# A change to a kernel

A Trainium2 kernel in raw Bass. Each change is traced through the code before it is run; then its result is given, and at the end why.

## The inputs

From the reference program:

~~~python
D_MODEL = 1024
BATCH = 1
SEQ = 128
DEPTH = 2
DEC_BATCH = 1
DEC_SEQ = 1024
PAST_LEN = 128
GRID_W = 64
CHUNK = 64
Q_BLOCK = 128
CONV_W = 3
EPS = 1e-6
GDN_HEADS = 4
GDN_DK = 128
GDN_DV = 128
GDN_WIDTH = GDN_HEADS * GDN_DV
N_HEADS = 8
KV_HEADS = 2
HEAD_DIM = 64
GROUP = N_HEADS // KV_HEADS
ATTN_WIDTH = N_HEADS * HEAD_DIM
KV_WIDTH = KV_HEADS * HEAD_DIM
ATTN_SCALE = HEAD_DIM ** -0.5
ROT_AXIS = HEAD_DIM // 2
ROPE_BASE = 10000.0
SSM_HEADS = 16
SSM_HEAD_DIM = 64
D_INNER = SSM_HEADS * SSM_HEAD_DIM
SSM_GROUPS = 2
SSM_STATE = 128
SSM_XBC = D_INNER + 2 * SSM_GROUPS * SSM_STATE
IN_SPLITS = (3 * GDN_WIDTH, GDN_WIDTH, 2 * GDN_HEADS, 2 * GDN_HEADS,
             ATTN_WIDTH, KV_WIDTH, KV_WIDTH, ATTN_WIDTH,
             SSM_XBC, D_INNER, 2 * SSM_HEADS,
             3 * D_MODEL)
IN_WIDTH = sum(IN_SPLITS)
kernel_name = 'hybrid_gdn_gqa_ssd_prefix_dit_step'
~~~

The reference program's inputs, by name, type and shape:

~~~text
x_prompt: float32 [1, 128, 1024]
x_sample: float32 [1, 1024, 1024]
cache_k: float32 [1, 2, 128, 2, 64]
cache_v: float32 [1, 2, 128, 2, 64]
state_gdn: float32 [1, 2, 2, 4, 128, 128]
state_ssm: float32 [1, 2, 2, 16, 64, 128]
c: float32 [1, 1024]
c_ctx: float32 [1024]
norm_w: float32 [2, 1024]
w_mod: float32 [2, 1024, 3072]
b_mod: float32 [2, 3072]
w_in: float32 [2, 1024, 9008]
gdn_conv_w: float32 [2, 3, 1536]
gdn_a_log: float32 [2, 2, 4]
gdn_dt_bias: float32 [2, 2, 4]
gdn_norm_w: float32 [2, 128]
attn_q_norm: float32 [2, 64]
attn_k_norm: float32 [2, 64]
ssm_conv_w: float32 [2, 3, 1536]
ssm_conv_b: float32 [2, 1536]
ssm_a_log: float32 [2, 2, 16]
ssm_dt_bias: float32 [2, 2, 16]
ssm_d: float32 [2, 16]
ssm_norm_w: float32 [2, 1024]
w_branch_a: float32 [2, 512, 1024]
w_branch_b: float32 [2, 512, 1024]
w_branch_c: float32 [2, 1024, 1024]
w_out: float32 [2, 1024, 1024]
final_norm_w: float32 [1024]
~~~

## The kernel

This version passes the check below. Parts that the changes do not touch are left out, as marked.

~~~python
from contextlib import ExitStack
import numpy as np
import concourse.bass as bass
from concourse import mybir
ALU = mybir.AluOpType
ACT = mybir.ActivationFunctionType
F32 = mybir.dt.float32
F32R = mybir.dt.float32r
AX_X = mybir.AxisListType.X
P = 128
DEPTH = 2
D_MODEL = 1024
# ... lines 13 to 15 left out
T = SAMPLE + PROMPT
NT = T // P
NS = SAMPLE // P
# ... lines 19 to 21 left out
SH, SP_, SG, SN = 16, 64, 2, 128
# ... lines 23 to 25 left out
THIRD = T // 3
# ... lines 27 to 42 left out
SOLVE = 32
C_ID, C_TRI, C_STRICT, C_ONE, C_NEG = 0, 1, 3, 5, 6
NC_ = 8
# ... lines 46 to 70 left out
def over(ap, n):
    return ap.unsqueeze(2).broadcast_to([ap.shape[0], ap.shape[1], n])
def again(ap, n):
    return ap.unsqueeze(1).broadcast_to([ap.shape[0], n, ap.shape[1]])
def backbone_kernel(nc, A, O, table, rope_table):
    with ExitStack() as ctx:
        sem_of = {}
        def sem(name):
            if name not in sem_of:
                sem_of[name] = ctx.enter_context(nc.semaphore(name))
            return sem_of[name]
        def dram(name, shape):
            return nc.dram_tensor(name, shape, F32, kind="Internal").ap()
# ... lines 84 to 89 stand in the diff
        adiag_d = dram("adiag_d", [2, P, SOLVE * SOLVE])
        adiag_p_d = dram("adiag_p_d", [2, 16, SOLVE * SOLVE])
        xy_d = dram("xy_d", [2, P, 2, SOLVE * SOLVE])
        xy_p_d = dram("xy_p_d", [2, 16, 2, SOLVE * SOLVE])
        base = 16512
        top = [base]
        def fixed(name, shape, dt=F32):
            size = int(np.prod(shape[1:])) * 4
            t = nc.alloc_sbuf_tensor_at(name, shape, dt, offset=top[0])
            top[0] += (size + 31) // 32 * 32
            return t
# ... lines 101 to 104 left out
        def place(r, name, shape, dt=F32):
            size = (int(np.prod(shape[1:])) * 4 + 31) // 32 * 32
            assert r[1] + size <= r[2], (name, r, size)
            t = nc.alloc_sbuf_tensor_at(name, shape, dt, offset=r[1])
            r[1] += size
            return t
        def fresh(r):
            return [r[0], r[0], r[2]]
        cst = fixed("cst", [P, NC_, P])
# ... lines 114 to 120 left out
        rows = fixed("rows", [P, 96])
# ... lines 122 to 124 left out
        dt_ = fixed("dt_", [P, NT, 2, SH])
        logd = fixed("logd", [P, NT, 2, 20])
        cum = fixed("cum", [P, 2, NT, 20])
        tot = fixed("tot", [P, 2, NT, 20])
        e_cum = fixed("e_cum", [P, 2, NT, 20])
        e_tot = fixed("e_tot", [P, 2, NT, 20])
        e_rest = fixed("e_rest", [P, 2, NT, 20])
        neg_e = fixed("neg_e", [P, 2, NT, GH])
        dt_rest = fixed("dt_rest", [P, 2, NT, SH])
        stat = fixed("stat", [P, 32])
        minus_half = fixed("minus_half", [P, 16])
        plus_half = fixed("plus_half", [P, GH])
        r_tok = fixed("r_tok", [P, NT])
        ACTV = region(2 * KT * T * 4)
        MRG = region(KT * T * 4)
        WT = region(6 * KT * GW * 4)
        EV = region(229344 - top[0])
# ... lines 142 to 163 left out
        at_tmp = list(a)
        tmp = place(a, "tmp", [P, T])
        vec_in = place(a, "vec_in", [P, P])
# ... lines 167 to 180 stand in the diff
        a = fresh(ACTV)
        xs = [[place(a, f"xs{d}{n}", [P, 1280]) for n in range(2)] for d in range(2)]
        c_t = [[place(a, f"c_t{d}{n}", [P, SG, P]) for n in range(2)] for d in range(2)]
        s_ssm = [place(a, f"s_ssm{d}", [P, D_MODEL]) for d in range(2)]
        s_kept = [place(a, f"s_kept{d}", [P, D_MODEL]) for d in range(2)]
        x_in = [place(a, f"x_in{d}", [P, SH, SP_]) for d in range(2)]
        y_tmp = [place(a, f"y_tmp{d}", [P, D_MODEL]) for d in range(2)]
# ... lines 188 to 237 left out
        half = ACTV[0] + 4 * T * 4
# ... lines 239 to 242 left out
        half = ACTV[0] + 12 * T * 4
# ... lines 244 to 266 left out
        x_tok = [place(a, f"x_tok{n}", [P, D_MODEL]) for n in range(2)]
        x_blk = [place(a, f"x_blk{n}", [P, KT, P]) for n in range(2)]
        f_gain = place(a, "f_gain", [P, D_MODEL])
        rows_wide = place(a, "rows_wide", [P, D_MODEL])
        rows_in = place(a, "rows_in", [P, P])
        dec = {}
        a = fresh(ACTV)
        for n in ("pre", "neg", "low", "e_abs", "e_low", "u", "s", "s2", "poly", "soft"):
# ... lines 275 to 280 stand in the diff
        PSUM = ctx.enter_context(nc.psum_tensor("PSUM", [P, 4096], F32))
        def bank(n, width=512, at=0):
            return PSUM[:, 512 * n + at:512 * n + at + width]
        def acc(b):
            return PSUM[:, 1536 * b:1536 * b + 1536].rearrange("p (c n) -> p c n", n=512)[:, :, 0:THIRD]
        def thirds(x):
            return x.rearrange("p (c n) -> p c n", n=THIRD)
        ident = cst[:, C_ID]
        ones = cst[:, C_ONE]
        block = ctx.enter_context(nc.Block())
        phase_done = sem("phase_done")
        waits_held = sem("waits_held")
        cst_in = sem("cst_in")
# ... lines 294 to 313 left out
        n_t = sem("n_t")
        n_h = sem("n_h")
        dt_loaded = sem("dt_loaded")
# ... lines 317 to 328 stand in the diff
        transposed = sem("transposed")
        squared = sem("squared")
        sums_made = sem("sums_made")
# ... lines 332 to 336 left out
        out_ready = sem("out_ready")
        tile_stored = sem("tile_stored")
        row_made = sem("row_made")
        row_out = sem("row_out")
# ... lines 341 to 390 left out
        tile_in = [sem(f"tile_in{i}") for i in range(2)]
# ... lines 392 to 443 left out
        def nth(l, t, k, of):
            return (l * of + k) * NT + t
        def loaded(l, p, i, k):
            return ((l * 5 + k) * (5 - p) + i + 1) * 16
# ... lines 448 to 486 left out
        def multiply_group(pe, l, n, p, m, kt, x_hi, x_lo):
            pe.wait_ge(w_ready[p], split_count(l, m) + 2)
            for b in range(2):
                pe.wait_ge(acc_free[b], l * NG + n + 1)
                for c in range(3):
                    lo, hi = c * THIRD, (c + 1) * THIRD
                    dst = bank(3 * b + c, THIRD)
# ... lines 494 to 507 left out
        def _(sp):
            sp.dma_start(cst[:], table.rearrange("p (c n) -> p c n", n=P)).then_inc(cst_in, 16)
            sp.dma_start(rope[:], rope_table.rearrange("p (t a d) -> p t a d", t=NT, a=2)).then_inc(cst_in, 16)
            sp.dma_start(rows_in[0:8], A["c"].rearrange("b (k p) -> (b k) p", p=P)).then_inc(cst_in, 16)
            sp.dma_start(rows_in[8:16], A["c_ctx"].rearrange("(k p) -> k p", p=P)).then_inc(cst_in, 16)
            sp.dma_start(rows_in[16:24], A["final_norm_w"].rearrange("(k p) -> k p", p=P)).then_inc(cst_in, 16)
            xsm = A["x_sample"].rearrange("b t d -> (b t) d")
            for t in range(NT):
                if t >= 2:
                    sp.wait_ge(tok_turned, t - 1)
                src = xsm[t * P:(t + 1) * P] if t < NS else A["x_prompt"].rearrange("b t d -> (b t) d")
                sp.dma_start(x_tok[t % 2][:], src).then_inc(tok_in[t % 2], 16)
            first_barrier(sp)
            with sp.Fori(0, DEPTH) as l:
# ... lines 522 to 531 left out
                for kind, pairs, col, _ in PROJ_RUNS:
# ... lines 533 to 535 left out
                        sp.dma_start(w_raw[1][:, :, P:P + 32], win[:, :, DT_COL:DT_COL + 32]).then_inc(dt_loaded, 16)
                    else:
                        groups(sp, base, 2 * pairs, lambda n, p, m, j: load_group(
# ... lines 539 to 548 stand in the diff
                def xt_store(t, p):
                    sp.wait_ge(out_ready, nth(l, t, 0, 1) + 1)
                    sp.dma_start(ssm_tok_d[t], xt[p][:]).then_inc(tile_stored, 16)
                    sp.wait_ge(tile_stored, nth(l, t, 0, 1) * 16 + 16)
                    sp.sem_inc(waits_held, 1)
                xin_load(0, 0)
                xin_load(1, 1)
                with sp.Fori(0, 3) as i:
# ... lines 557 to 586 left out
                def z_loads(buf, blk, n_blk, k):
                    def load(t, p):
                        sp.dma_start(buf[p][:], proj_d[blk:blk + n_blk, :, cols(t)].rearrange("k p t -> p k t")).then_inc(tile_in[p], 16)
# ... lines 590 to 616 left out
                def g_store(t):
                    p = t % 2
                    sp.wait_ge(gp_kk, l * NT + t + 1)
                    for d in range(2):
                        for c in range(4):
                            at = slice(c * SOLVE, (c + 1) * SOLVE)
                            src = g_out[p][at, 6 * d].rearrange("p (h t) -> p h t", t=P)[:, :, at]
                            dst = adiag_d[d, c * 32 + t * 4:c * 32 + t * 4 + 4] if t < NS else adiag_p_d[d].rearrange("(h c) n -> c h n", c=4)[c]
# ... lines 625 to 650 left out
                def inverse_loads(t):
                    for d in range(2):
                        tt = tile_of(t, d)
                        for c in range(4):
                            at = slice(c * SOLVE, (c + 1) * SOLVE)
                            src = xy_d[d, c * 32 + tt * 4:c * 32 + tt * 4 + 4] if tt < NS else xy_p_d[d, 4 * c:4 * c + 4]
# ... lines 657 to 713 left out
            for t in range(NT + 2):
# ... lines 715 to 718 left out
                if t >= 2:
                    sp.wait_ge(f_y, t - 1)
                    u = t - 2
                    dst = O["y_sample"].rearrange("b t d -> (b t) d")[u * P:(u + 1) * P] if u < NS else O["y_prompt"].rearrange("b t d -> (b t) d")
# ... lines 723 to 726 left out
        def _(pe):
# ... lines 728 to 743 left out
            with pe.Fori(0, DEPTH) as l:
# ... lines 745 to 750 left out
                for g in range(6):
# ... lines 752 to 758 left out
                    if g == 1:
# ... lines 760 to 764 left out
                        pe.transpose(bank(0, NV), vec_in[0:NV], ident[0:NV, 0:NV]).then_inc(vec_t, 1)
# ... lines 766 to 779 left out
                last.then_inc(decay_prod, 1)
                pe.wait_ge(decay_term, l * 3 + 2)
                for d in range(2):
                    pe.matmul(bank(1 + d, 180), cst[:, C_TRI + d], logd[:, :, d], start=True, stop=True)
                    last = pe.matmul(bank(3 + d, 180), ones, logd[:, :, d], start=True, stop=True)
                last.then_inc(decay_prod, 1)
                pe.wait_ge(decay_term, l * 3 + 3)
                pe.transpose(bank(5, P)[0:72], cum_g[:].rearrange("p t d h -> p (t d h)"), ident)
# ... lines 788 to 837 stand in the diff
                    for b in range(8):
                        last = pe.transpose(PSUM[:, d * 2048 + b * P:d * 2048 + (b + 1) * P], s_io[d][:, b], ident)
                    last.then_inc(ssm_prod[d], 1)
                def ssm_step(t, p, i):
                    for d in range(2):
                        before_ = l * 22 + (10 if isinstance(t, int) else t + 1)
# ... lines 844 to 885 left out
                for t in range(NT):
# ... lines 887 to 889 left out
                    for d in range(2):
                        for h in range(GH):
                            dst = bank(5 + d, P, h * P)
# ... lines 893 to 1027 left out
                def scores(t, u, h):
# ... lines 1029 to 1033 left out
                    for col, width, at in spans:
                        dst = PSUM[:, 1536 * s + at:1536 * s + at + width]
# ... lines 1036 to 1047 left out
                def attn(t, u, key_tiles, first=False):
                    n, nk = l * NT + t, len(key_tiles)
                    for h in range(AH):
# ... lines 1051 to 1062 left out
                        for j in range(nk):
                            dst = bank(6, P, j * P) if j < 4 else PSUM[:, 1536 * s + j * P:1536 * s + (j + 1) * P]
# ... lines 1065 to 1101 left out
        def _(act):
# ... lines 1103 to 1110 left out
            with act.Fori(0, DEPTH) as l:
                for at, name in ((V_NORM, "norm_w"), (V_BMOD, "b_mod"), (V_SBIAS, "ssm_conv_b"),
                                 (V_SNORM, "ssm_norm_w"), (V_GNORM, "gdn_norm_w")):
                    src = A[name][l].rearrange("(k p) -> k p", p=P)
# ... lines 1115 to 1117 left out
                for at, name in ((0, "gdn_a_log"), (8, "ssm_a_log"), (40, "gdn_dt_bias"), (48, "ssm_dt_bias")):
                    src = A[name][l].rearrange("d h -> (d h)")
# ... lines 1120 to 1148 left out
                act.activation(coef[:, :, 4:20], rows[:, 8:40].rearrange("p (d h) -> p d h", d=2), ACT.Exp).then_inc(coef_e, 1)
                barrier(act, l, 0)
                base, stored, conv, th = G_PROJ, 0, 0, 0
                for kind, pairs, col, _ in PROJ_RUNS:
                    def body(n, p, m, j, kind=kind, st=stored, cv=conv, tq=th):
                        for b in range(2):
                            act.wait_ge(acc_ready[b], acc_done(l, n, b))
                            if kind.startswith("conv"):
                                act.activation(thirds(conv_in[b][:, 1:1 + 2 * THIRD]), acc(b)[:, 0:2], ACT.Copy)
                                act.activation(conv_in[b][:, 1 + 2 * THIRD:1 + SAMPLE], acc(b)[:, 2, 0:THIRD - PROMPT], ACT.Copy)
                                act.activation(conv_in[b][:, SAMPLE + 2:T + 2], acc(b)[:, 2, THIRD - PROMPT:THIRD], ACT.Copy).then_inc(acc_free[b], 1)
# ... lines 1160 to 1162 left out
                            elif kind == "kv_small" and j == 1:
                                act.activation(thirds(wide[b][0:32]), acc(b)[0:32], ACT.Copy).then_inc(acc_free[b], 1)
                            else:
                                act.wait_ge(leave_free[b], l * 35 + j + (st + 1))
                                if kind == "silu":
                                    act.activation(thirds(leave[b][:, 0:T]), acc(b), ACT.Tanh, scale=0.5).then_inc(th_ready[b], 1)
                                else:
                                    f, sc = (ACT.Tanh, 0.5) if kind == "tanh" else (ACT.Copy, 1.0)
                                    act.activation(thirds(leave[b][:, 0:T]), acc(b), f, scale=sc).then_inc(leave_ready[b], 1)
# ... lines 1172 to 1183 left out
                act.activation(dec["e_abs"][:], dec["neg"][:], ACT.Exp)
                act.activation(dec["e_low"][:], dec["low"][:], ACT.Exp).then_inc(decay_exp, 1)
                act.wait_ge(decay_term, l * 3 + 3)
# ... lines 1187 to 1215 stand in the diff
                    act.activation(s_ssm[d][:], PSUM[:, d * 2048:d * 2048 + 1024], ACT.Copy).then_inc(state[d], 1)
                for d in range(2):
                    act.wait_ge(ssm_prod[d], l * 20 + 20)
                    act.activation(s_io[d][:], PSUM[:, d * 2048:d * 2048 + 1024].rearrange("p (b n) -> p b n", n=P), ACT.Copy).then_inc(ssm_s_out, 1)
                barrier(act, l, 4)
                def y_copy(t, p, i):
                    act.activation(y_st[p][:], y_acc[:, t], ACT.Copy).then_inc(y_copied, 1)
                def ssm_post(t, p, i):
# ... lines 1224 to 1227 left out
                    if not is_tile(t, NT - 2) and not is_tile(t, NT - 1):
                        act.activation(y_st[p][:], y_acc[:, t + 2], ACT.Copy).then_inc(y_copied, 1)
                    act.wait_ge(scaled, nth(l, t, 0, 4) + 1)
                    act.activation(b_hi[:, :, cols(t)], yzw[p][:], ACT.Copy).then_inc(hi_made, 1)
# ... lines 1232 to 1243 left out
                for t in range(NT):
# ... lines 1245 to 1254 left out
                    act.activation(g_sq[:], PSUM[:, 0:1024].rearrange("p (h d) -> p h d", d=GD), ACT.Square).then_inc(squared, 1)
# ... lines 1256 to 1263 left out
                def take(t, d, what, n, at, buf, first, step, scale):
                    act.wait_ge(g_mm[d], made(l, t, what))
                    for rs, cs in at:
                        width = cs.stop - cs.start
                        src = bank(n).rearrange("p (h t) -> p h t", t=P)
                        src = src[rs, :, cs] if what in ("T5", "Y5") else src[rs, :, 0:width]
# ... lines 1270 to 1313 left out
                def attn_prep(t, p, i):
# ... lines 1315 to 1317 left out
                    act.activation(q_stack[:, t], PSUM[:, 1024:2048].rearrange("p (h t) -> p h t", t=P), ACT.Copy).then_inc(a_q, 1)
# ... lines 1319 to 1321 left out
                def attn(t, u, nk):
                    n, ns = l * NT + t, l * NS + t
                    width = nk * P
                    for h in range(AH):
# ... lines 1326 to 1331 left out
                        if nk > 1:
                            act.wait_ge(at_t[1], ns * AH + h + 1)
                            act.activation(prob_t[s][:, 4:9], PSUM[:, 1536 * s + 512:1536 * s + T].rearrange("p (j t) -> p j t", t=P), ACT.Copy).then_inc(at_c[1], 1)
                    act.wait_ge(gated, nth(l, t, 2, 3) + 1)
                    act.activation(b_hi[:, 0:4, cols(t)], o_bz[:], ACT.Copy).then_inc(hi_made, 1)
# ... lines 1337 to 1342 left out
                for k in range(KT):
                    act.activation(b_hi[:, k], merged[:, k], ACT.Copy).then_inc(m_hi, 1)
                barrier(act, l, 14)
            for t in range(NT):
# ... lines 1347 to 1351 left out
                act.activation(rows_wide[:], PSUM[:, 1024 * (t % 2):1024 * (t % 2) + 1024], ACT.Square,
                               accum_out=stat[:, 16 + t:17 + t]).then_inc(f_sq, 1)
        @block.gpsimd
        def _(pool):
            for b in range(2):
                pool.sem_inc(leave_free[b], 1)
                pool.sem_inc(wide_free[b], 1)
            pool.memset(minus_half[:], -0.5)
            pool.memset(plus_half[:], 0.5)
            for t in range(NT):
                pool.wait_ge(first_c, t + 1)
                pool.sem_inc(waits_held, 1)
                pool.dma_start(x_d[:, :, cols(t)].rearrange("k p t -> p k t"), x_blk[t % 2][:]).then_inc(x_out[t % 2], 16)
            pool.wait_ge(x_out[0], 80)
            pool.wait_ge(x_out[1], 64)
            first_barrier(pool)
            with pool.Fori(0, DEPTH) as l:
# ... lines 1369 to 1372 left out
                for kind, pairs, col, blk in PROJ_RUNS:
                    at = SAMPLE + 1 if kind.startswith("conv") else SAMPLE
                    def body(n, p, m, j, at=at, blk=blk, st=stored):
                        for b in range(2):
                            pool.wait_ge(leave_ready[b], l * 35 + j + (st + 1))
                            pool.sem_inc(waits_held, 1)
# ... lines 1379 to 1381 left out
                            pool.sem_inc(leave_free[b], 1)
                    if kind == "kv_small":
                        body(base, 0, base // 2, 0)
                    else:
                        groups(pool, base, 2 * pairs, body)
# ... lines 1387 to 1419 stand in the diff
                        tt = t if isinstance(t, int) or d == 0 else (NS - 1) - t
                        pool.wait_ge(scan_in[d][p], scan_loaded(l, p, 2 * i + 2))
                        pool.sem_inc(waits_held, 1)
                        pool.wait_ge(state[d], l * 22 + (10 if isinstance(t, int) else t + 1))
                        pool.sem_inc(waits_held, 1)
                        pool.tensor_tensor(x_in[d][:], xs[d][p][:, 0:D_MODEL].rearrange("p (h q) -> p h q", q=SP_), over(dt_rest[:, d, tt], SP_), ALU.mult).then_inc(ssm_side[d], 1)
                        pool.tensor_tensor(s_kept[d][:].rearrange("p (h q) -> p h q", q=SP_), s_ssm[d][:].rearrange("p (h q) -> p h q", q=SP_), over(e_tot[:, d, tt, 4:20], SP_), ALU.mult).then_inc(ssm_side[d], 1)
                tiles(pool, ssm_step)
                barrier(pool, l, 4)
                def ssm_post(t, p, i):
# ... lines 1430 to 1432 left out
                    pool.tensor_tensor(yzw[p][:], yz[p][:], over(vec[:, V_SNORM:V_SNORM + 8], P), ALU.mult).then_inc(scaled, 1)
# ... lines 1434 to 1443 left out
                pool.sem_inc(g_clear, 1)
# ... lines 1445 to 1510 left out
        def _(dve):
# ... lines 1512 to 1524 left out
            with dve.Fori(0, DEPTH) as l:
# ... lines 1526 to 1572 left out
                for kind, pairs, col, blk0 in PROJ_RUNS:
                    def body(n, p, m, j, kind=kind, st=stored, cv=conv, tq=th):
                        for b in range(2):
                            if kind.startswith("conv"):
# ... lines 1577 to 1585 left out
                                dve.scalar_tensor_tensor(out, conv_in[b][:, 2:T + 3], tap(2), out, ALU.mult, ALU.add).then_inc(conv_mid[b], 1)
                                dve.wait_ge(th_ready[b], l * 20 + j + (tq + 1))
                                dve.scalar_tensor_tensor(leave[b][:, 0:T + 1], leave[b][:, 0:T + 1], 1.0, out, ALU.add, ALU.mult).then_inc(leave_ready[b], 1)
                            elif kind == "silu":
                                dve.wait_ge(th_ready[b], l * 20 + j + (tq + 1))
                                dve.scalar_tensor_tensor(thirds(leave[b][:, 0:T]), thirds(leave[b][:, 0:T]), 1.0, acc(b), ALU.add, ALU.mult).then_inc(leave_ready[b], 1)
# ... lines 1592 to 1604 left out
                        groups(dve, base, 2 * pairs, body)
                    stored += 1 if kind == "kv_small" else 2 * pairs
                    conv += 2 * pairs if kind.startswith("conv") else 0
# ... lines 1608 to 1614 stand in the diff
                dve.tensor_tensor(D["pre"][:, :, 8:48], pre_ps[:, :, 8:48], again(rows[:, 40:80], NT), ALU.add)
                dve.drain()
                dve.tensor_scalar(D["neg"], D["pre"], -1.0, None, ALU.mult)
# ... lines 1618 to 1621 left out
                dve.tensor_scalar(D["u"], D["e_abs"], 2.0, None, ALU.add)
# ... lines 1623 to 1637 left out
                dve.scalar_tensor_tensor(D["soft"], D["poly"], 2.0, D["u"], ALU.mult, ALU.add)
                dve.tensor_scalar(D["s"], D["e_abs"], 1.0, None, ALU.add)
# ... lines 1640 to 1642 left out
                dve.tensor_tensor(beta[:].rearrange("p t d h -> p t (d h)"), D["e_low"][:, :, 0:8], D["s"][:, :, 0:8], ALU.mult)
                dve.tensor_copy(dt_[:].rearrange("p t d h -> p t (d h)"), D["soft"][:, :, 16:48])
                for d in range(2):
# ... lines 1646 to 1698 stand in the diff
                    if isinstance(t, int):
                        for d in range(2):
                            dve.memset(s_ssm[d][:], 0.0).then_inc(state[d], 1)
                    for d in range(2):
                        tt = t if isinstance(t, int) or d == 0 else (NS - 1) - t
                        dve.wait_ge(ssm_prod[d], l * 20 + t * 2 + 2)
                        dve.sem_inc(waits_held, 1)
                        dve.tensor_tensor(y_tmp[d][:].rearrange("p (h q) -> p h q", q=SP_), PSUM[:, 2048 * d:2048 * d + 1024].rearrange("p (h q) -> p h q", q=SP_),
                                          over(e_cum[:, d, tt, 4:20], SP_), ALU.mult)
                        dve.wait_ge(ssm_prod[d], l * 20 + t * 2 + 3)
                        dve.sem_inc(waits_held, 1)
                        dve.wait_ge(ssm_side[d], n * 2 + 2)
                        dve.tensor_tensor(s_ssm[d][:], s_kept[d][:], PSUM[:, 2048 * d + 1024:2048 * d + 2048], ALU.add).then_inc(state[d], 1)
# ... lines 1712 to 1715 left out
                def gate_y(t, p, i):
                    dve.wait_ge(tile_in[p], loaded(l, p, i, 1))
                    dve.wait_ge(transposed, nth(l, t, 1, 5) + 1)
                    dve.tensor_tensor(yz[p][:], PSUM[:, 2048 * p:2048 * p + 1024].rearrange("p (k t) -> p k t", t=P), z_c[p][:], ALU.mult).then_inc(gated, 1)
                def ssm_post(t, p, i):
# ... lines 1721 to 1726 left out
                    dve.tensor_tensor(b_lo[:, :, cols(t)], yzw[p][:], b_hi[:, :, cols(t)].bitcast(F32), ALU.subtract).then_inc(lo_made, 1)
# ... lines 1728 to 1730 left out
                dve.tensor_scalar(stat[:, 0:NT], stat[:, 0:NT], 1.0 / D_MODEL, 4 * EPS, ALU.mult, ALU.add).then_inc(n_ms, 1)
# ... lines 1732 to 1799 left out
                for s, rs, d in ((0, slice(0, P), 0), (1, slice(0, P), 1), (2, slice(0, 32), 0), (2, slice(32, 64), 1)):
                    dst = u_sol[rs, s].rearrange("p (i j) -> p j i" if d else "p (j i) -> p j i", i=SOLVE)
# ... lines 1802 to 1812 left out
                for s, rs, d in ((0, slice(0, P), 0), (1, slice(0, P), 1), (2, slice(0, 32), 0), (2, slice(32, 64), 1)):
                    scale = over(bk2_p[rs, s], SOLVE) if d else again(bk2_p[rs, s], SOLVE)
# ... lines 1815 to 2003 left out
~~~

## The check

Each version is built for the chip and then run in the instruction-level simulator with its race detector on. The run must end, and the outputs must be finite and agree with the reference within bounds. A version can fail by a data race, a semaphore race, a deadlock, NaN or inf, wrong values, a read of memory that it has not written, or a refusal by the build. The simulator fills memory that was never written with NaN and refuses most reads of bytes that still belong to an earlier tile.

## Change 1, to the kernel above

~~~diff
--- before.py
+++ after.py
@@ -84,6 +84,7 @@
         x_d = dram("x_d", [KT, P, T])
         proj_d = dram("proj_d", [NB_PROJ, P, T])
         ssm_tok_d = dram("ssm_tok_d", [NT, P, 1280])
+        ssmrow_d = dram("ssmrow_d", [NT, 2, 2 * SH, P])
         gdn_tile_d = dram("gdn_tile_d", [NT, P, 7, 512])
         cumrow_d = dram("cumrow_d", [2 * NT * GH, P])
         betarow_d = dram("betarow_d", [2, NT * GH, P])
@@ -167,14 +168,14 @@
         a = fresh(ACTV)
         xin = [place(a, f"xin{n}", [P, 12, P]) for n in range(2)]
         xt = [place(a, f"xt{n}", [P, 1280]) for n in range(2)]
-        after = place(a, "after", [P, SH, P])
-        before = place(a, "before", [P, SH, P])
-        e_ssm = place(a, "e_ssm", [P, SH, P])
-        w_f = place(a, "w_f", [P, SH, P])
+        e_ssm = [place(a, f"e_ssm{d}", [P, SH, P]) for d in range(2)]
+        w_ssm = [place(a, f"w_ssm{d}", [P, SH, P]) for d in range(2)]
         a2 = fresh(WT)
-        w_b = place(a2, "w_b", [P, SH, P])
-        x_dt = [place(a2, f"x_dt{n}", [P, SH, SP_]) for n in range(2)]
-        d_x = place(a2, "d_x", [P, SH, SP_])
+        s_row = [place(a2, f"s_row{d}", [34, SH, P], F32R) for d in range(2)]
+        s_col = [place(a2, f"s_col{d}", [34, P], F32R) for d in range(2)]
+        head_of = place(a2, "head_of", [32, SH])
+        x_dt = [[place(a2, f"x_dt{n}{d}", [P, SH, SP_]) for d in range(2)] for n in range(2)]
+        d_x = [place(a2, f"d_x{n}", [P, SH, SP_]) for n in range(2)]
         cb = [place(a2, f"cb{n}", [P, 2, SG, P]) for n in range(2)]
         a = fresh(MRG)
         y_acc = place(a, "y_acc", [P, NT, D_MODEL])
@@ -275,6 +276,8 @@
             dec[n] = place(a, f"dec_{n}", [P, NT, 48])
         r_diag = place(at_tmp, "r_diag", [P, NT, P])
         rest = place(a, "rest", [P, 2, NT, 20])
+        ssm_hl = place(a, "ssm_hl", [P, NT, 2, 2, SH], F32R)
+        ssm_rows = place(a, "ssm_rows", [P, 5, P], F32R)
         cum_g = place(a, "cum_g", [P, NT, 2, GH])
         beta_g = place(a, "beta_g", [P, 2, NT, GH])
         row_sb = place(a, "row_sb", [2 * NT * GH, 3, P])
@@ -317,12 +320,14 @@
         decay_prod = sem("decay_prod")
         decay_term = sem("decay_term")
         decay_exp = sem("decay_exp")
-        sp_prod = sem("sp_prod")
-        sp_fwd = sem("sp_fwd")
-        sp_bwd = sem("sp_bwd")
+        s_in = [sem(f"s_in{i}") for i in range(2)]
+        sp_d = sem("sp_d")
         sp_e = sem("sp_e")
+        sp_cb = sem("sp_cb")
+        sp_w = sem("sp_w")
+        sp_dx = sem("sp_dx")
+        sp_y = sem("sp_y")
         sp_yd = sem("sp_yd")
-        sp_y = sem("sp_y")
         states_out = sem("states_out")
         y_copied = sem("y_copied")
         y_ss_read = sem("y_ss_read")
@@ -539,10 +544,14 @@
                             sp, l, p, m, win[:, :, bass.ds(j * GW + col, GW)]))
                     base += 2 * pairs
                 barrier(sp, l, 1)
-                sp.wait_ge(row_made, l + 1)
+                sp.wait_ge(row_made, l * 2 + 1)
                 sp.dma_start(cumrow_d, row_sb[:, 0]).then_inc(row_out, 16)
                 sp.dma_start(betarow_d.rearrange("d r n -> r d n"), row_sb[0:NT * GH, 1:3]).then_inc(row_out, 16)
-                sp.wait_ge(row_out, l * 32 + 32)
+                sp.wait_ge(row_made, l * 2 + 2)
+                flat_rows = ssmrow_d.rearrange("t d r n -> (t d r) n")
+                sp.dma_start(flat_rows[0:512].rearrange("(c p) n -> p c n", p=P), ssm_rows[:, 0:4].bitcast(F32)).then_inc(row_out, 16)
+                sp.dma_start(flat_rows[512:576], ssm_rows[0:64, 4].bitcast(F32)).then_inc(row_out, 16)
+                sp.wait_ge(row_out, l * 64 + 64)
                 barrier(sp, l, 2)
                 def xin_load(t, p):
                     sp.dma_start(xin[p][:], proj_d[B_XBC:B_XBC + 12, :, cols(t)].rearrange("k p t -> p k t")).then_inc(tile_in[p], 16)
@@ -788,50 +797,53 @@
                 for d in range(2):
                     last = pe.transpose(bank(5, P, P + d * P)[0:36], beta_g[:, d].rearrange("p t h -> p (t h)"), ident)
                 last.then_inc(decay_prod, 1)
+                ssm_cols = ssm_hl[:].rearrange("p t d s h -> p (t d s h)").bitcast(F32)
+                for c in range(5):
+                    width = 128 if c < 4 else 64
+                    last = pe.transpose(bank(6, P, c * P)[0:width] if c < 4 else bank(7, P)[0:width], ssm_cols[:, c * P:c * P + width], ident)
+                last.then_inc(decay_prod, 1)
                 barrier(pe, l, 2)
-                def y_products(n, late):
+                def y_products(t, half):
+                    n, p = l * NT + t, t % 2
+                    pe.wait_ge(sp_w, n * 4 + 2 + 2 * half)
+                    for h in range(8 * half, 8 * half + 8):
+                        dst = PSUM[:, h * SP_:(h + 1) * SP_]
+                        pe.matmul(dst, w_ssm[0][:, h], x_dt[p][0][:, h], start=True, stop=False)
+                        last = pe.matmul(dst, w_ssm[1][:, h], x_dt[p][1][:, h], start=False, stop=True)
+                    last.then_inc(sp_y, 1)
+                def exponents(t, d):
+                    n = l * NT + t
+                    if d == 0:
+                        for e in range(2):
+                            pe.wait_ge(s_in[e], (n + 1) * 32)
                     for half in range(2):
-                        pe.wait_ge(sp_fwd, n * 6 + (5 + late + half))
-                        pe.wait_ge(sp_bwd, n * 4 + (3 + late + half))
-                        for h in range(8 * half, 8 * half + 8):
-                            dst = PSUM[:, h * SP_:(h + 1) * SP_]
-                            pe.matmul(dst, w_f[:, h], x_dt[0][:, h], start=True, stop=False)
-                            last = pe.matmul(dst, w_b[:, h], x_dt[1][:, h], start=False, stop=True)
-                    last.then_inc(sp_y, 1)
-                def ssm_prep(t, p, i):
-                    n = l * NT + t
-                    first = isinstance(t, int) and t == 0
-                    pe.wait_ge(tile_in[p], loaded(l, p, i, 0))
-                    if not first:
-                        pe.wait_ge(sp_fwd, n * 6 - 2)
-                    if not (isinstance(t, int) and t < 2):
-                        pe.wait_ge(sp_yd, n - 1)
-                    for k in range(10):
-                        pe.transpose(PSUM[:, k * P:(k + 1) * P], xin[p][:, k], ident)
+                        if t or d:
+                            pe.wait_ge(sp_e, n * 4 + 2 * d + half - 1)
+                        for c in range(2):
+                            hs = slice(8 * half + 4 * c, 8 * half + 4 * c + 4)
+                            last = pe.matmul(bank(3 + 2 * half + c), s_col[d][:], s_row[d][:, hs].rearrange("k h t -> k (h t)"), start=True, stop=True)
+                        last.then_inc(sp_d, 1)
+                for t in range(NT):
+                    n, p = l * NT + t, t % 2
+                    pe.wait_ge(tile_in[p], loaded(l, p, t // 2, 0))
+                    if t >= 2:
+                        pe.wait_ge(sp_yd, (n - 1) * 2)
+                    for b in range(10):
+                        pe.transpose(PSUM[:, b * P:(b + 1) * P], xin[p][:, b], ident)
+                    pe.wait_ge(sp_cb, n)
                     for g in range(SG):
                         last = pe.matmul(bank(7, P, g * P), xin[p][:, 8 + g], xin[p][:, 10 + g], start=True, stop=True)
                     last.then_inc(transposed, 1)
-                    for half in range(2):
-                        if not first:
-                            pe.wait_ge(sp_e, n * 2 + (half - 1))
-                        pe.wait_ge(sp_fwd, n * 6 + (1 if first else -1) + half)
-                        pe.wait_ge(sp_bwd, n * 4 + (1 if first else -1) + half)
-                        for h in range(8 * half, 8 * half + 8):
-                            dst = PSUM[:, 1536 + h * P:1536 + (h + 1) * P]
-                            pe.matmul(dst, after[:, h], cst[:, C_TRI], start=True, stop=False)
-                            last = pe.matmul(dst, before[:, h], cst[:, C_TRI + 1], start=False, stop=True)
-                        last.then_inc(sp_prod, 1)
-                    pe.wait_ge(out_ready, nth(l, t, 0, 1) + 1)
-                    if not first:
-                        y_products(n - 1, 2)
-                ssm_prep(0, 0, 0)
-                ssm_prep(1, 1, 0)
-                with pe.Fori(0, 3) as i:
-                    for p in range(2):
-                        ssm_prep(i * 2 + (p + 2), p, i + 1)
-                ssm_prep(NT - 1, 0, 4)
-                pe.wait_ge(sp_yd, l * NT + NT - 1)
-                y_products(l * NT + NT - 1, 0)
+                    exponents(t, 0)
+                    pe.wait_ge(out_ready, n + 1)
+                    if t:
+                        y_products(t - 1, 0)
+                    exponents(t, 1)
+                    if t:
+                        y_products(t - 1, 1)
+                pe.wait_ge(sp_yd, (l * NT + NT - 1) * 2)
+                for half in range(2):
+                    y_products(NT - 1, half)
                 barrier(pe, l, 3)
                 for d in range(2):
                     pe.wait_ge(state_in[d], l * 32 + 16)
@@ -1187,29 +1199,32 @@
                 act.activation(e_cum[:], cum[:], ACT.Exp)
                 act.activation(e_tot[:], tot[:], ACT.Exp)
                 act.activation(e_rest[:], rest[:], ACT.Exp).then_inc(decay_exp, 1)
-                act.wait_ge(decay_prod, l * 3 + 3)
+                act.wait_ge(decay_prod, l * 4 + 3)
                 act.activation(row_sb[:, 0], bank(5, P)[0:72], ACT.Copy)
                 act.activation(row_sb[0:36, 1:3], bank(5, 2 * P, P)[0:36].rearrange("p (d n) -> p d n", n=P), ACT.Copy).then_inc(row_made, 1)
+                act.wait_ge(decay_prod, l * 4 + 4)
+                act.activation(ssm_rows[:, 0:4], bank(6).rearrange("p (c n) -> p c n", n=P), ACT.Copy)
+                act.activation(ssm_rows[0:64, 4], bank(7, P)[0:64], ACT.Copy).then_inc(row_made, 1)
                 barrier(act, l, 2)
-                def ssm_prep(t, p, i):
-                    n = l * NT + t
+                for t in range(NT):
+                    n, p = l * NT + t, t % 2
                     act.wait_ge(transposed, nth(l, t, 0, 5) + 1)
-                    if not (isinstance(t, int) and t < 2):
-                        act.wait_ge(tile_stored, nth(l, t, 0, 1) * 16 - 16)
+                    if t >= 2:
+                        act.wait_ge(tile_stored, (n - 1) * 16)
                     act.activation(xt[p][:], PSUM[:, 0:1280], ACT.Copy).then_inc(out_ready, 1)
-                    for half in range(2):
-                        if not (isinstance(t, int) and t == 0):
-                            act.wait_ge(sp_fwd, n * 6 + (1 + half))
-                            act.wait_ge(sp_bwd, n * 4 + (1 + half))
-                        act.wait_ge(sp_prod, n * 2 + 1 + half)
-                        hs = slice(8 * half, 8 * half + 8)
-                        act.activation(e_ssm[:, hs], PSUM[:, 1536 + 1024 * half:2560 + 1024 * half].rearrange("p (h l) -> p h l", l=P), ACT.Exp).then_inc(sp_e, 1)
-                ssm_prep(0, 0, 0)
-                ssm_prep(1, 1, 0)
-                with act.Fori(0, 3) as i:
-                    for p in range(2):
-                        ssm_prep(i * 2 + (p + 2), p, i + 1)
-                ssm_prep(NT - 1, 0, 4)
+                    for d in range(2):
+                        for half in range(2):
+                            act.wait_ge(sp_d, n * 4 + 2 * d + half + 1)
+                            if t:
+                                act.wait_ge(sp_w, n * 4 - 3 + 2 * half + d)
+                            hs = slice(8 * half, 8 * half + 8)
+                            src = PSUM[:, 1536 + 1024 * half:2560 + 1024 * half].rearrange("p (h l) -> p h l", l=P)
+                            act.activation(e_ssm[d][:, hs], src, ACT.Exp).then_inc(sp_e, 1)
+                    if t >= 2:
+                        act.wait_ge(sp_yd, (n - 1) * 2)
+                    for h in range(SH):
+                        last = act.activation(d_x[p][:, h], xt[p][:, h * SP_:(h + 1) * SP_], ACT.Copy, scale=rows[:, 80 + h:81 + h])
+                    last.then_inc(sp_dx, 1)
                 barrier(act, l, 3)
                 for d in range(2):
                     act.wait_ge(ssm_prod[d], l * 20 + 1)
@@ -1387,33 +1402,19 @@
                     stored += 1 if kind == "kv_small" else 2 * pairs
                     base += 2 * pairs
                 barrier(pool, l, 1)
+                pool.tensor_tensor(head_of[:], ident[0:32, 0:SH], ident[0:32, SH:32], ALU.add)
+                pool.drain()
+                for d in range(2):
+                    pool.tensor_scalar(s_row[d][0:32], over(head_of[:], P), -1.0, None, ALU.mult)
+                    pool.tensor_copy(s_col[d][32:34], ones[32:34])
                 barrier(pool, l, 2)
-                def build_before(t):
-                    for half in range(2):
-                        hs = slice(8 * half, 8 * half + 8)
-                        pool.tensor_tensor(before[:, hs], again(cst[:, C_STRICT + 1], 8), over(logd[:, t, 1, 4 + 8 * half:12 + 8 * half], P), ALU.mult).then_inc(sp_bwd, 1)
-                def ssm_prep(t, p, i):
-                    n = l * NT + t
-                    last_tile = isinstance(t, int) and t == NT - 1
-                    if not last_tile:
-                        pool.wait_ge(sp_prod, n * 2 + 2)
-                        build_before(t + 1)
-                    pool.wait_ge(out_ready, nth(l, t, 0, 1) + 1)
-                    if not (isinstance(t, int) and t == 0):
-                        pool.wait_ge(sp_y, n)
-                    xh = xt[p][:, 0:D_MODEL].rearrange("p (h q) -> p h q", q=SP_)
-                    pool.tensor_tensor(x_dt[1][:], xh, over(dt_[:, t, 1], SP_), ALU.mult)
-                    for g in range(SG):
-                        pool.wait_ge(sp_e, n * 2 + 1 + g)
-                        pool.wait_ge(sp_fwd, n * 6 + 4)
-                        pool.tensor_tensor(w_b[:, 8 * g:8 * g + 8], e_ssm[:, 8 * g:8 * g + 8], again(cb[p][:, 1, g], 8), ALU.mult).then_inc(sp_bwd, 1)
-                build_before(0)
-                ssm_prep(0, 0, 0)
-                ssm_prep(1, 1, 0)
-                with pool.Fori(0, 3) as i:
-                    for p in range(2):
-                        ssm_prep(i * 2 + (p + 2), p, i + 1)
-                ssm_prep(NT - 1, 0, 4)
+                for t in range(NT):
+                    for d in range(2):
+                        if t:
+                            pool.wait_ge(sp_d, (l * NT + t) * 4 - 2 + 2 * d)
+                            pool.sem_inc(waits_held, 1)
+                        pool.dma_start(s_row[d][32:34].rearrange("s h n -> s (h n)"), ssmrow_d[t, d].rearrange("(s h) n -> s (h n)", s=2)).then_inc(s_in[d], 16)
+                        pool.dma_start(s_col[d][0:32], ssmrow_d[t, d]).then_inc(s_in[d], 16)
                 barrier(pool, l, 3)
                 def ssm_step(t, p, i):
                     for d in range(2):
@@ -1608,7 +1609,7 @@
                     th += 2 * pairs if kind.startswith("conv") or kind == "silu" else 0
                     base += 2 * pairs
                 barrier(dve, l, 1)
-                dve.wait_ge(decay_prod, l * 3 + 1)
+                dve.wait_ge(decay_prod, l * 4 + 1)
                 D = {k: v[:] for k, v in dec.items()}
                 pre_ps = bank(0, 432).rearrange("p (t c) -> p t c", c=48)
                 dve.tensor_copy(D["pre"][:, :, 0:8], pre_ps[:, :, 0:8])
@@ -1646,53 +1647,49 @@
                     dve.tensor_tensor(logd[:, :, d, 0:4], D["soft"][:, :, 8 + 4 * d:12 + 4 * d], again(coef[:, d, 0:4], NT), ALU.mult)
                     last = dve.tensor_tensor(logd[:, :, d, 4:20], D["soft"][:, :, 16 + 16 * d:32 + 16 * d], again(coef[:, d, 4:20], NT), ALU.mult)
                 last.then_inc(decay_term, 1)
-                dve.wait_ge(decay_prod, l * 3 + 2)
+                dve.wait_ge(decay_prod, l * 4 + 2)
                 for d in range(2):
                     dve.tensor_copy(cum[:, d].rearrange("p t h -> p (t h)"), bank(1 + d, 180))
                     dve.tensor_copy(tot[:, d].rearrange("p t h -> p (t h)"), bank(3 + d, 180))
                     dve.tensor_copy(cum_g[:, :, d], bank(1 + d, 180).rearrange("p (t h) -> p t h", h=20)[:, :, 0:GH])
                     dve.tensor_copy(beta_g[:, d], beta[:, :, d])
                 dve.drain()
+                for d in range(2):
+                    dve.tensor_copy(ssm_hl[:, :, d, 0], cum[:, d, :, 4:20])
+                dve.drain()
+                for d in range(2):
+                    dve.tensor_tensor(ssm_hl[:, :, d, 1], cum[:, d, :, 4:20], ssm_hl[:, :, d, 0].bitcast(F32), ALU.subtract)
                 dve.tensor_tensor(rest[:], tot[:], cum[:], ALU.subtract).then_inc(decay_term, 1)
                 dve.wait_ge(decay_exp, l * 2 + 2)
                 for d in range(2):
                     dve.tensor_scalar(neg_e[:, d], e_cum[:, d, :, 0:4], -1.0, None, ALU.mult)
                     dve.tensor_tensor(dt_rest[:, d], dt_[:, :, d], e_rest[:, d, :, 4:20], ALU.mult)
                 barrier(dve, l, 2)
-                def build_after(t):
+                def y_sum(t, half):
+                    dve.wait_ge(sp_y, (l * NT + t) * 2 + 1 + half)
+                    cols_ = slice(512 * half, 512 * half + 512)
+                    dve.tensor_tensor(y_acc[:, t, cols_], PSUM[:, cols_], d_x[t % 2][:].rearrange("p h q -> p (h q)")[:, cols_], ALU.add).then_inc(sp_yd, 1)
+                for t in range(NT):
+                    n, p = l * NT + t, t % 2
+                    dve.wait_ge(transposed, nth(l, t, 0, 5) + 1)
+                    for d in range(2):
+                        last = dve.tensor_tensor(cb[p][:, d], bank(7, 256).rearrange("p (g l) -> p g l", l=P), again(cst[:, C_TRI + d], SG), ALU.mult)
+                    last.then_inc(sp_cb, 1)
+                    dve.wait_ge(out_ready, n + 1)
+                    for d in range(2):
+                        dve.tensor_tensor(x_dt[p][d][:], xt[p][:, 0:D_MODEL].rearrange("p (h q) -> p h q", q=SP_), over(dt_[:, t, d], SP_), ALU.mult)
+                    dve.drain()
+                    dve.wait_ge(sp_dx, n)
                     for half in range(2):
+                        if t:
+                            y_sum(t - 1, half)
                         hs = slice(8 * half, 8 * half + 8)
-                        dve.tensor_tensor(after[:, hs], again(cst[:, C_STRICT], 8), over(logd[:, t, 0, 4 + 8 * half:12 + 8 * half], P), ALU.mult).then_inc(sp_fwd, 1)
-                def y_sum(t):
-                    dve.wait_ge(sp_y, l * NT + t + 1)
-                    dve.tensor_tensor(y_acc[:, t], PSUM[:, 0:D_MODEL], d_x[:].rearrange("p h q -> p (h q)"), ALU.add).then_inc(sp_yd, 1)
-                def ssm_prep(t, p, i):
-                    n = l * NT + t
-                    last_tile = isinstance(t, int) and t == NT - 1
-                    dve.wait_ge(transposed, nth(l, t, 0, 5) + 1)
-                    for d in range(2):
-                        dve.tensor_tensor(cb[p][:, d], bank(7, 256).rearrange("p (g l) -> p g l", l=P), again(cst[:, C_TRI + d], SG), ALU.mult).then_inc(sp_fwd, 1)
-                    if not last_tile:
-                        dve.wait_ge(sp_prod, n * 2 + 2)
-                        build_after(t + 1)
-                    if not (isinstance(t, int) and t == 0):
-                        y_sum(t - 1)
-                    xh = xt[p][:, 0:D_MODEL].rearrange("p (h q) -> p h q", q=SP_)
-                    dve.drain()
-                    dve.wait_ge(out_ready, nth(l, t, 0, 1) + 1)
-                    dve.tensor_tensor(x_dt[0][:], xh, over(dt_[:, t, 0], SP_), ALU.mult)
-                    dve.tensor_tensor(d_x[:], xh, over(rows[:, 80:96], SP_), ALU.mult)
-                    for g in range(SG):
-                        dve.wait_ge(sp_e, n * 2 + 1 + g)
-                        dve.tensor_tensor(w_f[:, 8 * g:8 * g + 8], e_ssm[:, 8 * g:8 * g + 8], again(cb[p][:, 0, g], 8), ALU.mult).then_inc(sp_fwd, 1)
-                build_after(0)
-                ssm_prep(0, 0, 0)
-                ssm_prep(1, 1, 0)
-                with dve.Fori(0, 3) as i:
-                    for p in range(2):
-                        ssm_prep(i * 2 + (p + 2), p, i + 1)
-                ssm_prep(NT - 1, 0, 4)
-                y_sum(NT - 1)
+                        for d in range(2):
+                            dve.wait_ge(sp_e, n * 4 + 2 * d + half + 1)
+                            dve.scalar_tensor_tensor(w_ssm[d][:, hs], e_ssm[d][:, hs], 1.0, again(cb[p][:, d, half], 8), ALU.min, ALU.mult).then_inc(sp_w, 1)
+                dve.wait_ge(sp_dx, l * NT + NT)
+                for half in range(2):
+                    y_sum(NT - 1, half)
                 barrier(dve, l, 3)
                 def ssm_step(t, p, i):
                     n = l * NT + t
~~~

### Trace

1. Hunks in order.
 - DRAM `ssmrow_d` [9,2,32,128] is added.
 - ACTV loses `after`, `before`, `w_f` and gains paired `e_ssm`, `w_ssm`. WT loses `w_b` and gains `s_row`, `s_col`, `head_of`, four `x_dt`, two `d_x`.
 - The decay area gains `ssm_hl`, `ssm_rows`.
 - Semaphores `sp_prod`, `sp_fwd`, `sp_bwd` go; `s_in`, `sp_d`, `sp_cb`, `sp_w`, `sp_dx` come.
 - SP stores the new rows; `row_made` counts 2 and `row_out` 64 per layer.
 - PE makes five transposes into banks 6 and 7, then new unrolled loops over 9 tiles.
 - ACT copies the rows, does four Exps per tile, and `d_x`.
 - Pool builds constants between barriers 1 and 2, then only issues DMAs.
 - DVE splits hi/lo, and forms `cb`, `x_dt`, `w_ssm` and `y_sum`.

2. Space. `stored` at 35 groups per layer for a width of 9008 gives GW = 256, so WT holds 6*8*256*4 = 49152 bytes. The list is 2*8192 + 2*512 + 64 + 4*4096 + 2*4096 + 2*2048 = 46144. It fits by 3008. ACTV holds 12288 + 10240 + 16384 + 16384 = 55296 of 73728. The decay area grows by 2304 + 2560 to about 26 KiB. No refusal here.

3. Algebra. `head_of[k,h]` is 1 for k = h and k = h+16. Rows 0..31 of `s_row` are its negative and those of `s_col` are hi then lo of cum; rows 32, 33 are hi/lo by head against ones. The product at [j,h,t] is cum[h,t] - cum[h,j]. The old code summed `STRICT` times logd under `TRI`, giving the same sum over j<k<=t for d=0 and t<=k<j for d=1. `cb` [j,t] is masked by `C_TRI + d`, so each direction keeps its valid half, diagonal included. Values agree; hi plus lo keeps the precision.

4. In the masked half the exponent is positive, and Exp may give +inf. Does inf times 0 become NaN? `scalar_tensor_tensor(..., 1.0, ..., ALU.min, ALU.mult)` takes the minimum first, so 1*0 = 0. The finite path holds for the outputs. An inf in `e_ssm` itself depends on input magnitudes not printed; this stays a residual doubt, since the stated requirement names the outputs.

5. Row layout. `ssm_cols` is flat (t d s h), 576 columns; chunks 4*128 + 64. `flat_rows` is (t d r) with r = s*16+h, the same index; `"(c p) n -> p c n"` matches chunk c, row p. Partitions 64.. of chunk 4 stay unwritten, and `ssm_rows[0:64, 4]` is all that is read.

6. Decay counters. PE raises `decay_prod` four times per layer; waits are l*4+1, +2, +3, +4. PE reads `ssm_hl` after `decay_term` l*3+3, carried by `rest`, the DVE instruction after the lo subtracts; the Trainium skill has DVE as strict FIFO, so its completion covers them. hi is read after `dve.drain()`. Fine. `row_out` has four DMAs, 64, and one wait for all.

7. Casting DMA. Pool writes F32R tiles from F32 DRAM; the Trainium skill's DMA page says a float32r destination casts and that only GpSimd DMAs cast. `pool.dma_start` is that queue, while SP bitcasts its sources to F32. Legal. Partition starts of 32 and 0 are legal too.

8. Could the constants be clobbered in WT? Pool writes `s_row[d][0:32]` and `s_col[d][32:34]` after barrier 1. Six weight buffers account for all of WT, and the projection ends at barrier 1; the PE lines 766 to 779 are left out, so a late WT reader cannot be excluded from print. Each layer rewrites the constants. `head_of` is read after `pool.drain()` by the same cores.

9. s_in. For tile t, d=0 Pool waits sp_d 4n-2: t=1, l=0 gives 2, both halves of exponents(0,0). d=1 waits 4n = 4. PE waits (n+1)*32 on both before exponents(t,0); the next pair on each is issued only after PE's own later sp_d, so 32 cannot be reached by a mixture.

10. Banks 3..6. Exponents number idx = 4n+2d+half waits sp_e idx-1, the Exp two before, which read the same bank pair. t=1, d=0, half=0: 3, i.e. Exp(0,1,0) done. t=8, d=1, half=1, l=0: 34, i.e. Exp(8,0,1), whose index is 33. ACT reads one pair while PE fills the other; no collision.

11. e_ssm and w_ssm. DVE increments half outer, d inner; ACT's wait 4n-3+2*half+d equals 4(n-1)+2*half+d+1. At n=1, half=1, d=0 it is 3, the third w. Correct. DVE overwrites `w_ssm[..][hs]` only after `y_sum(t-1, half)` saw sp_y, so PE had read it.

12. Banks 0..2. Transposes of t wait sp_yd (n-1)*2: t=2 gives 2, y_sum(0) complete. y_products(t-1) follow out_ready n+1, so ACT has drained the banks. Half 0 uses bank 0, half 1 bank 1; DVE reads one as PE writes the other. Each head's start/stop pair is finished before the next start clears the bank's bits. The tail waits (9l+8)*2, y_sum(7), before y_products(8).

13. Bank 7: PE waits sp_cb n, so DVE has masked tile n-1. The row copy from bank 7 lies before barrier 2.

14. Reuse of xt, x_dt, d_x. xt[p] at t is written after `transposed`, itself after y_sum(t-2), which DVE issues after x_dt(t-2); the store is covered by tile_stored (n-1)*16. ACT's own `d_x` read of xt comes after Exp(t,1), whose PE producer waited out_ready n+1, so the xt write has completed. x_dt[p] of t-2 was consumed before y_sum(t-2) ended. d_x[p] waits sp_yd (n-1)*2, and y_sum(t-1) waits sp_dx n.

15. Deadlock at a middle tile, t=4. PE: transposes need y_sum(2), done in DVE tile 3. exponents(4,0) need Exp(3,1,*), which need w(2). y_products(3,0) needs w(3,half 0), finished in DVE tile 3. exponents(4,1) need Exp(4,0,*), which need w(3,*,0). y_products(3,1) needs w(3,half 1). DVE: y_sum(3,0), w(4,half 0) needing Exp(4,1,0), then y_sum(3,1). Does w(4,half 0,d=1) wait on something behind y_sum(3,1)? Exp(4,1,0) needs w(3,0,1) and exponents(4,1) only. No cycle. Nor does ACT's d_x(4), which needs y_sum(2).

16. First and last. At t=0 the skipped waits are covered by barrier 2; loaded uses t//2, 0..4, as the old calls did. Per layer sp_d, sp_e, sp_w gain 36, sp_y and sp_yd 18, sp_cb and sp_dx 9, matching n = 9l+t in layer 1.

17. Weighing. Every printed reuse, counter and bank closes. The riskiest new access is the repeated DMA into `s_row[d][32:34]`, closed by `pool.wait_ge(sp_d, (l * NT + t) * 4 - 2 + 2 * d)`. What remains is an intermediate inf before the minimum, depending on magnitude, and the unseen WT readers. The forecast is a pass.

Verdict before the run: it passes the check (chance of passing: 70 in 100).

### Result

The version produced NaN or inf.

~~~text
NonfiniteError: dt.float32@PSUM_set+1536:[[4096, 128], [1, 1024]]_acted has 1539 nonfinite elements, 1.174163818359375%
~~~

## Trying a fix

Step 4 named this. `PSUM_set+1536`, 1024 wide on 128 partitions, is `src` at half 0; `_acted` marks its Exp, with 1539 elements overflowed. The check refuses them before DVE's `ALU.min`. The clamp must precede Exp: Exp(-Relu(-x)), staged in `e_ssm`, for both halves.

~~~diff
--- before.py
+++ after.py
@@ -1220,5 +1220,7 @@
                             hs = slice(8 * half, 8 * half + 8)
                             src = PSUM[:, 1536 + 1024 * half:2560 + 1024 * half].rearrange("p (h l) -> p h l", l=P)
-                            act.activation(e_ssm[d][:, hs], src, ACT.Exp).then_inc(sp_e, 1)
+                            act.activation(e_ssm[d][:, hs], src, ACT.Relu, scale=-1.0)
+                            act.drain()
+                            act.activation(e_ssm[d][:, hs], e_ssm[d][:, hs], ACT.Exp, scale=-1.0).then_inc(sp_e, 1)
                     if t >= 2:
                         act.wait_ge(sp_yd, (n - 1) * 2)
~~~

Relu bounds the Exp argument at zero, so every result lies in 0 to 1; valid entries keep their values. `act.drain()` orders the staged write before its read. `sp_e` still rises once, after the PSUM read, and the `sp_w` wait still guards `e_ssm`; no space is added. The remaining risk is a later fault that this stop hid, such as in the converted row DMAs, so a pass is likely but not sure. Chance of passing: 80 in 100.

The patched version passed the check.

The pass bears out that Exp's unbounded argument made the nonfinite results; the patched version was not run on a chip. For the check the patch cures the fault, and the change's structure stays. Each Exp gains a Relu and an `act.drain()` before it. `ALU.min` with 1.0 on DVE now only repeats the bound and could go; no run tested that.

## Why change 1 failed

The deciding rule comes from the check: a nonfinite result of an Exp activation fails, even if a later instruction would remove it. The old kernel summed `C_STRICT` terms under `C_TRI`, so each direction added nothing to the triangle that it does not use, and no exponent was positive. That `logd` is never positive rests on left-out lines; the pass with every exponent clamped at zero fits it. On a chip the clamp and the zero mask would likely give 0 for +inf (not run).

On a chip. Only the checker objects to this; by the code and the pages no harm to the result on a chip follows (not run).

The trace in hindsight. Step 4 saw the +inf but settled it with "so 1*0 = 0. The finite path holds for the outputs", on the view that the requirement names the outputs. The check lists "NaN or inf" as a failure without limiting it to them. The clamp itself shows that exponents above zero were expected, and nothing printed bounds `cum[h,t] - cum[h,j]` over 128 tokens below Exp's overflow. Step 3 holds for the kept halves, of which it speaks; it did not record that the removed code never formed the other half. Step 17 named the DMA into `s_row[d][32:34]` as the riskiest access; it listed the inf among what remained, yet forecast a pass. In step 2 the decay area is 25696 bytes, about 25 KiB and not 26; it fits either way. The 46144 bytes of step 2 and the `sp_e` wait of 34 in step 10 hold. The patched version passes with those counts unchanged.

To carry over. When a masked sum under Exp is replaced by a difference of running sums, bound the exponent in the discarded triangle too, unless it is known to stay below Exp's overflow. A minimum or a zero mask after Exp does not satisfy a checker that inspects the Exp's own result.
